# A change to a kernel

A Trainium2 kernel in raw Bass. Each change is traced through the code before it is run; then its result is given, and at the end why.

## The inputs

From the reference program:

~~~python
D_MODEL = 1024
BATCH = 1
SEQ = 512
DEPTH = 1
N_MIXERS = 2
RMS_EPS = 1e-6
MLA_HEADS = 8
QK_NOPE_DIM = 128
QK_ROPE_DIM = 64
V_HEAD_DIM = 128
Q_LORA_RANK = 384
KV_LORA_RANK = 256
ROPE_THETA = 10000.0
Q_BLOCK = 128
MLA_WIDTH = MLA_HEADS * V_HEAD_DIM
MLA_QK_DIM = QK_NOPE_DIM + QK_ROPE_DIM
MLA_IN_WIDTH = Q_LORA_RANK + KV_LORA_RANK + QK_ROPE_DIM + MLA_WIDTH
HYENA_WIDTH = D_MODEL
HYENA_ORDER = 2
SHORT_CONV = 3
POS_EMB_DIM = 33
POS_BANDS = (POS_EMB_DIM - 1) // 2
FILTER_HIDDEN = 64
N_DIRS = 2
DECAY_TARGET = 1e-2
FAST_DECAY_PCT = 0.3
SLOW_DECAY_PCT = 1.5
MIN_DECAY = math.log(DECAY_TARGET) / SLOW_DECAY_PCT
MAX_DECAY = math.log(DECAY_TARGET) / FAST_DECAY_PCT
FILTER_OUT_GAIN = 0.05
HYENA_IN_WIDTH = (HYENA_ORDER + 1) * HYENA_WIDTH + HYENA_WIDTH
GLA_HEADS = 4
GLA_DK = D_MODEL // 2
GLA_DV = D_MODEL
GLA_GATE_RANK = 16
GLA_TAU = 16.0
GLA_CHUNK = 64
DSA_HEADS = 8
DSA_HEAD_DIM = 128
DSA_LATENT = 256
IDX_HEADS = 8
IDX_DIM = 64
DSA_TOPK = 256
def setup_inputs(seed=0):
    out = dict(first_inputs(seed))
    for name, value in second_inputs(seed + 1).items():
        if name != "x":
            out[name + "_2"] = value
    return out
def setup_inputs(seed=0):
    import zlib
    import numpy as np
    out = dict(_drawn_inputs(seed))
    spreads = {}
    factors = {'l0_norm': 8.0,
     'l0_q_norm': 8.0,
     'l0_kv_norm': 8.0,
     'final_norm': 10.643,
     'gla_w_gate_up_2': 3.104,
     'gla_b_gate_2': 8.0,
     'gla_norm_g_2': 19.182,
     'dsa_kv_norm_g_2': 4.52,
     'norm2_g_2': 8.96}
    for name, (base, spread) in spreads.items():
        noise = np.random.default_rng([zlib.crc32(name.encode()), seed]).standard_normal(out[name].shape)
        drawn = base * np.exp(spread * noise) if base else spread * noise
        out[name] = __import__('jax').numpy.asarray(drawn.astype(out[name].dtype))
    for name, factor in factors.items():
        out[name] = (out[name] * factor).astype(out[name].dtype)
    return out
~~~

## The kernel

This version passes the check below. Parts that the changes do not touch are left out, as marked.

~~~python
from contextlib import ExitStack
import numpy as np
import concourse.bass as bass
from concourse import mybir
F32 = mybir.dt.float32
F32R = mybir.dt.float32r
U32 = mybir.dt.uint32
ALU = mybir.AluOpType
ACT = mybir.ActivationFunctionType
AXX = mybir.AxisListType.X
P = 128
T = 512
NT = 4
EPS = 1e-6
ITEM = 2048
H = 8
# ... lines 17 to 19 left out
ND = 3
# ... lines 21 to 24 left out
NR = 3
# ... lines 26 to 32 left out
for _name, _n in (("l0_norm", 8), ("l0_q_norm", 3), ("l0_kv_norm", 2), ("final_norm", 8), ("c_2", 8),
                  ("b_ada_2", 48), ("norm1_g_2", 8), ("gla_b_gate_2", 4), ("gla_norm_g_2", 8),
                  ("dsa_kv_norm_g_2", 2), ("norm2_g_2", 8), ("final_norm_g_2", 8)):
# ... lines 36 to 46 stand in the diff
        + [(name, k, ITEM) for i in range(4)
# ... lines 48 to 58 left out
        self.sem, self.by, self.n, self.at, self.counting = sem, by, 0, {}, True
    def begin(self):
        self.n, self.counting = 0, False
    def of(self, step):
        self.n += self.by
        if self.counting:
            assert step not in self.at, step
            self.at[step] = self.n
        assert self.at[step] == self.n, step
        return self.sem
# ... lines 69 to 71 left out
        return self.sem, max(self.at.values(), default=0)
class Waits:
    def __init__(self, engine):
        self.engine, self.passed = engine, {}
    def wait_ge(self, *steps):
        for sem, value in steps:
            if self.passed.get(sem.name, 0) < value:
                self.passed[sem.name] = value
                self.engine.wait_ge(sem, value)
class Counted:
    def then_inc(self, sem, by=1):
        return self
    def matmul(self, *args, **kwargs):
        return self
    def wait_ge(self, *args):
        return self
# ... lines 88 to 92 left out
        self.free, self.of = free, {}
    def fill(self, q, step):
        b, emptied = self.free.pop(0)
        self.of[step] = b
        for sig, name in emptied:
            q.wait_ge(sig[name])
        return b
    def give(self, step, *emptied):
        self.free.append((self.of[step], emptied))
class Local:
    def __init__(self, L, at=0):
        self.L, self.at = L, at
# ... lines 105 to 109 left out
def F(ap):
    return ap.bitcast(F32)
def mul(e, o, a, b, start, stop=False):
    return e.matmul(o, a, b, start=start, stop=stop, skip_group_check=True)
# ... lines 114 to 123 left out
def build(nc, ins, out):
    ctx = ExitStack()
    with ctx:
        def sb(name, n, dt=F32):
            return ctx.enter_context(nc.sbuf_tensor(name, [P, n], dt))
        sigs = []
        def sig(name, by=1):
            sigs.append(Sig(ctx.enter_context(nc.semaphore(name)), by))
            return sigs[-1]
        raw = sb("raw", NR * ITEM)
# ... lines 134 to 136 left out
        cst = sb("cst", NCONST)
        vec = sb("vec", NVEC)
        ada = sb("ada", 48)
# ... lines 140 to 145 left out
        turned = low.enter_context(ExitStack())
        kz = turned.enter_context(nc.sbuf_tensor("kz", [P, 4 * T], F32R))
        psum = [ctx.enter_context(nc.psum_tensor(f"bank{i}", [P, 512], F32))[:, :] for i in range(8)]
        free = [(b, ()) for b in psum]
        l0_banks, mla_banks, out_banks, gla_banks, sel_banks = (Banks(free) for _ in range(5))
# ... lines 151 to 153 left out
        def C(name):
            o, n = CONST[name]
            return cst[:, o:o + n]
# ... lines 157 to 159 left out
        def AD(part, k):
            return ada[:, part * 8 + k:part * 8 + k + 1]
        def xt(k):
# ... lines 163 to 169 stand in the diff
        KZ = Parts(kz, 1024)
# ... lines 171 to 177 stand in the diff
        in_gates = [sig(f"in_gates{i}", 16) for i in range(RING)]
        in_hidden = [sig(f"in_hidden{i}", 16) for i in range(RING)]
# ... lines 180 to 182 left out
        act_hi, dve_lo = sig("act_hi"), sig("dve_lo")
        pe_l0, act_l0, dve_l0, pool_l0 = (sig(n) for n in ("pe_l0", "act_l0", "dve_l0", "pool_l0"))
        pe_mla, act_mla, dve_mla = (sig(n) for n in ("pe_mla", "act_mla", "dve_mla"))
        pe_out, act_out, dve_out, pool_out = (sig(n) for n in ("pe_out", "act_out", "dve_out", "pool_out"))
        pe_gla, act_gla, dve_gla, pool_gla = (sig(n) for n in ("pe_gla", "act_gla", "dve_gla", "pool_gla"))
        pe_sel, act_sel, dve_sel, pool_sel = (sig(n) for n in ("pe_sel", "act_sel", "dve_sel", "pool_sel"))
# ... lines 189 to 195 left out
        spent = {}
# ... lines 197 to 202 left out
        def before(i, half):
            if TURN[i] < 2:
                return ()
            s, step = spent[SPLIT[TURN[i] - 2], half]
# ... lines 207 to 213 stand in the diff
                if i - NR in TURN:
                    q.wait_ge(act_hi[i - NR, 1], dve_lo[i - NR, 1])
                else:
                    q.wait_ge(dve_dsa["ada", i - NR])
            e.dma_start(raw_at(i), ins[name] if k is None else ins[name][k]).then_inc(in_raw[i % NR].of(i), 16)
# ... lines 219 to 232 stand in the diff
                q.wait_ge(*ready(k))
                m = mul3(e, o, a(k), b(k), k == 0, k == nk - 1)
            return m
        def chunk(i, c, width=256):
            hi, lo = hi_lo(i)
# ... lines 238 to 241 left out
        def project(e, q, b, i, c, src, ready, nk=8, width=256):
            half = c if by_half(i) else 1
            q.wait_ge(act_hi[i, half], dve_lo[i, half])
            return mm3(e, q, b, chunk(i, c, width), src, ready, nk)
# ... lines 246 to 260 left out
        def copy(e, dst, src):
            return e.activation(dst, src, ACT.Copy)
        loc = Local(L)
        cq, ckv, kpe, gate = loc(1536), loc(1024), loc(T), loc(4096)
        l0_dg, l0_tmp, l0_sum = loc(T), loc(4 * T), loc(T)
        silc = loc(1024)
        ada_w = [loc(1024) for _ in range(3)]
        l0_sq, l0_xn = [l0_tmp[:, 0:T], l0_tmp[:, T:2 * T]], [l0_tmp[:, 2 * T:3 * T], l0_tmp[:, 3 * T:4 * T]]
        R, l0_dg2, l0_pet = l0_dg, l0_tmp[:, 2 * T:4 * T], l0_sum
# ... lines 270 to 287 stand in the diff
            e.dma_start(rope, ins["rope"]).then_inc(in_rope.of("rope"), 16)
            e.dma_start(silc, ins["c_rows"]).then_inc(in_c.of("l0"), 16)
            for i in range(3):
# ... lines 291 to 317 stand in the diff
                    square_sums(e, q, b, 0, l0_sum, True)
# ... lines 319 to 346 stand in the diff
                    q.wait_ge(pool_l0["sum", k - 2])
                e.activation(l0_sq[(k - 1) % 2] if k else l0_sum, xt(k), ACT.Square).then_inc(act_l0.of(("square", k)))
# ... lines 349 to 383 stand in the diff
                q.wait_ge(in_x[k // 2]["x"])
# ... lines 385 to 397 stand in the diff
                    q.wait_ge(pe_l0["x sum"])
                    e.tensor_scalar(stat_a[:, 0:4], l0_banks.of["x sum"][:, 0:4], 1.0 / 1024, EPS, ALU.mult,
                                    ALU.add).then_inc(dve_l0.of("x mean"))
                    q.wait_ge(act_l0["x root"])
# ... lines 402 to 434 stand in the diff
                        e.tensor_scalar(stat_b[:, 4 * g:4 * g + 4], l0_banks.of["c sum"][:, 4 * g:4 * g + 4], 1.0 / n, EPS,
                                        ALU.mult, ALU.add).then_inc(dve_l0.of(("c mean", g)))
                    q.wait_ge(act_l0["c root"])
                    e.reciprocal(stat_b[:, 0:8], stat_b[:, 0:8]).then_inc(dve_l0.of("c recip"))
# ... lines 439 to 459 stand in the diff
                q.wait_ge(act_l0["square", k], *([pool_l0["sum", k - 1]] if k > 1 else [act_l0["square", 0]]))
# ... lines 461 to 467 stand in the diff
        mla_p = [[loc(T) for _ in range(2)] for _ in range(NT)]
# ... lines 469 to 472 left out
        def c_ready(k):
# ... lines 474 to 476 left out
        def og_ready(k):
            return act_mla["og", k], dve_mla["og", k]
        def load_ahead(e, q, first, last):
# ... lines 480 to 498 stand in the diff
                if j == 1:
                    spent[iq, 0] = spent[iq, 1] = pe_mla, ("q", hd)
                    hi, lo = hi_lo(ikv)
# ... lines 502 to 559 left out
        Y0 = Parts(xhl, 4096)
# ... lines 561 to 575 stand in the diff
                    if hd > 0:
                        q.wait_ge(pe_mla["o", hd - 1])
# ... lines 578 to 592 left out
            for hd in range(H + 1):
# ... lines 594 to 601 left out
# ... lines 602 to 630 stand in the diff
                        q.wait_ge(pe_mla["v", pair, half])
# ... lines 632 to 643 left out
            def soften(hd):
# ... lines 645 to 652 left out
                for qt in range(NT):
# ... lines 654 to 656 left out
                    q.wait_ge(dve_mla["recip", hd, qt])
                    e.tensor_scalar(p, p, st[:, 3:4], None, ALU.mult).then_inc(dve_mla.of(("p", hd, qt)))
# ... lines 659 to 665 stand in the diff
                q.wait_ge(act_mla["og", hd], dve_mla["o", hd])
                e.tensor_tensor(lo, og, F(hi), ALU.subtract).then_inc(dve_mla.of(("og", hd)))
            q.wait_ge(pe_l0.all(), act_l0.all())
            head(0)
            for hd in range(H + 1):
# ... lines 671 to 678 left out
# ... lines 679 to 686 stand in the diff
        out_part = [out_tmp[:, i * T:(i + 1) * T] for i in range(4)]
        n_vec = {name: vec[:, VEC[name][0]:VEC[name][0] + 8] for name in ("norm1_g_2", "final_norm", "norm2_g_2")}
        def xm_ready(k):
            return act_out["x", k], dve_out["x", k]
# ... lines 691 to 699 stand in the diff
# ... lines 700 to 747 left out
        def modulate_dve(e, q, act, dve, R, flat=None):
# ... lines 749 to 773 left out
                e.tensor_scalar(stat_a[:, 4 * g:4 * g + 4], out_banks.of["sum"][:, 4 * g:4 * g + 4], 1.0 / 1024, (EPS, 0.0)[g],
                                ALU.mult, ALU.add).then_inc(dve_out.of(("mean", g)))
# ... lines 776 to 798 left out
                e.tensor_tensor(out_sum[g], out_sum[g], square_at(n), ALU.add).then_inc(pool_out.of(("sum", n)))
        turned.close()
        L2 = low.enter_context(nc.sbuf_tensor("L2", [P, 4 * T], F32))
        loc = Local(L)
        YM = loc(4096)
        glow, iw, ik = loc(T), loc(32), loc(T)
        keep = loc.at
        wgu, la = loc(T), loc(T)
# ... lines 807 to 809 left out
        S = [loc2(256) for _ in range(7)]
        la_c = la.rearrange("p (c i) -> p c i", c=8)
# ... lines 812 to 832 stand in the diff
                i = IT["w_gla", 3 * h]
# ... lines 834 to 837 left out
# ... lines 838 to 844 stand in the diff
                q.wait_ge(act_hi[i, 1], dve_lo[i, 1])
# ... lines 846 to 909 left out
            for what, h in GLA_STEPS:
                if what == "project":
                    first(h)
# ... lines 913 to 923 stand in the diff
                         scale=8.0 ** -0.5).then_inc(act_gla.of("iw"))
# ... lines 925 to 970 left out
            for what, h in GLA_STEPS:
# ... lines 972 to 975 left out
# ... lines 976 to 982 stand in the diff
                split_lo(e, q, IT["w_gla", 3 * h] + 1)
# ... lines 984 to 1017 left out
                e.tensor_scalar(st[:, 0:4], gla_banks.of["sum", h][:, 0:4], 1.0 / 256, EPS, ALU.mult, ALU.add
                                ).then_inc(dve_gla.of(("mean", h)))
# ... lines 1020 to 1053 left out
        loc = Local(L, keep)
        ck, sel_dg, sel_tmp = loc(1024), loc(T), loc(1024)
        iq = loc(4 * T)
# ... lines 1057 to 1059 left out
        loc = Local(L, keep + 1024)
        Mb = loc(1280)
# ... lines 1062 to 1068 stand in the diff
                b = sel_banks.fill(q, ("iq", c))
# ... lines 1070 to 1083 left out
            sel_banks.give("sum", (dve_sel, "mean"))
# ... lines 1085 to 1091 stand in the diff
                    rows = slice(64 * (hh % 2), 64 * (hh % 2) + 64)
# ... lines 1093 to 1141 left out
            e.tensor_scalar(stat_a[:, 0:4], sel_banks.of["sum"][:, 0:4], 1.0 / 256, EPS, ALU.mult, ALU.add
                            ).then_inc(dve_sel.of("mean"))
# ... lines 1144 to 1200 left out
        loc = Local(L, keep2)
# ... lines 1202 to 1218 left out
        def sync_dsa(e, q):
            q.wait_ge(pe_sel.all(), act_sel.all(), dve_sel.all())
# ... lines 1221 to 1227 stand in the diff
                for _ in ada_after(hd):
# ... lines 1229 to 1420 left out
        loc = Local(L, keep)
# ... lines 1422 to 1425 left out
            return act_mix["ym", k], dve_mix["ym", k]
# ... lines 1427 to 1433 stand in the diff
                for m in range(8):
# ... lines 1435 to 1498 left out
            e.tensor_scalar(stat_a[:, 0:4], mix_banks.of["sum"][:, 0:4], 1.0 / 1024, EPS, ALU.mult, ALU.add
                            ).then_inc(dve_mix.of("mean"))
# ... lines 1501 to 1510 left out
                e.tensor_tensor(mix_sum, mix_sum, mix_sq[(m - 1) % 3], ALU.add).then_inc(pool_mix.of(("sum", m)))
# ... lines 1512 to 1518 left out
        def ch_sb(name, n, dt=F32):
            return choice.enter_context(nc.sbuf_tensor(name, [P, n], dt))[:, :]
# ... lines 1521 to 1546 left out
        def pick_keys(e, q, done, h, c, t0):
            s = pq_s[h % 2]
            pick16(e, q, done, ("keys", h, c, t0),
# ... lines 1550 to 1556 stand in the diff
                    i = IT["w_pq", h]
# ... lines 1558 to 1810 left out
        def sync_u(e, q):
            for g in range(NG):
                if g == NG - 2:
                    q.wait_ge(pe_u["one-hot", TD - 4], dve_u["one-hot", TD - 4], act_u["gates", TD - 4],
# ... lines 1815 to 1822 stand in the diff
# ... lines 1823 to 1909 left out
            def second(n):
                q.wait_ge(act_v["a", g, n], dve_v["gated", g, n])
                e.tensor_tensor(a_at(g, n, 1), h[:, n * TD:(n + 1) * TD], F(a_at(g, n, 0)), ALU.subtract
                                ).then_inc(dve_v.of(("a", g, n)))
# ... lines 1914 to 2007 left out
            e.tensor_scalar(stat_a[:, 0:4], v_banks.of["sum"][:, 0:4], 1.0 / 1024, EPS, ALU.mult, ALU.add
                            ).then_inc(dve_v.of("mean"))
# ... lines 2010 to 2098 left out
def layouts(inputs):
    a = {k: np.asarray(v) for k, v in inputs.items()}
    def cols(w, chunks):
        w = np.concatenate([w[:, c] for c in chunks], axis=1)
        n = w.shape[1] // 256
        return w.reshape(8, P, n, 2, P).transpose(2, 1, 3, 0, 4).reshape(n, P, 2048)
    def sl(a0, n):
        return [slice(a0 + i * P, a0 + (i + 1) * P) for i in range(n // P)]
    r = {}
    r["xT"] = a["x"][0].T
    vecs = []
    for name in VEC:
        vecs.append(a[name].reshape(-1, P).T)
# ... lines 2112 to 2123 stand in the diff
    cos, sin = np.cos(ang).astype(f).T, np.sin(ang).astype(f).T
# ... lines 2125 to 2138 stand in the diff
    r["w_ada"] = a["w_ada_2"][0].T.reshape(24, 2, P, 1024).transpose(0, 2, 1, 3).reshape(24, P, 2048)
    r["c_rows"] = np.broadcast_to(a["c_2"], (P, 1024))
    w = a["w_in_2"][0]
# ... lines 2142 to 2148 stand in the diff
        ch += sl(gv + h * 256, 256) + sl(gr + h * 256, 256)
    r["w_gla"] = cols(w, ch)
    r["w_gla"][1::3] = r["w_gla"][1::3].reshape(4, P, 2, 8, P).transpose(0, 1, 3, 2, 4).reshape(4, P, 2048)
    for name, at, n in (("w_za", za, 1024), ("w_zb", zb, 1024), ("w_dkv", dkv, 256), ("w_iq", iq, 512),
                        ("w_dq", dq, 1024)):
# ... lines 2154 to 2175 left out
~~~

## The check

Each version is built for the chip and then run in the instruction-level simulator with its race detector on. The run must end, and the outputs must be finite and agree with the reference within bounds. A version can fail by a data race, a semaphore race, a deadlock, NaN or inf, wrong values, a read of memory that it has not written, or a refusal by the build. The simulator fills memory that was never written with NaN and refuses most reads of bytes that still belong to an earlier tile.

## Change 1, to the kernel above

~~~diff
--- before.py
+++ after.py
@@ -36,11 +36,12 @@
     VEC[_name] = (_at, _n)
     _at += _n
 NVEC = _at
-CONST = {"ident": (0, 128), "ones": (128, 128), "iota": (256, 128), "rel": (384, 512), "reset": (896, 512)}
+CONST = {"ident": (0, 128), "ones": (128, 128), "swap": (256, 128), "iota": (256, 128), "rel": (384, 512),
+         "reset": (896, 512)}
 NCONST = 1408
-PLAN = ([("l0_in", i, ITEM) for i in range(8)]
-        + [(name, i, n) for i in range(4) for name, n in (("l0_uq", 1536), ("l0_ukv", 1024))]
-        + [("l0_out", i, ITEM) for i in range(4)] + [("w_small", None, ITEM)]
+PLAN = ([("l0_in", i, ITEM) for i in range(7)]
+        + [(name, i, n) for i in range(4) for name, n in (("l0_uq", 1152), ("l0_ukv", 1024))]
+        + [("l0_out", i, ITEM) for i in range(4)] + [("w_small", None, 1024)]
         + [("w_gla", 3 * h + j, ITEM) for what, h in GLA_STEPS for j in (range(2) if what == "project" else (2,))]
         + [("w_iq", i, ITEM) for i in range(2)] + [("w_dkv", 0, ITEM)]
         + [(name, i, ITEM) for i in range(4) for name in ("w_za", "w_ba")]
@@ -163,7 +164,7 @@
             return XT[:, k * T:(k + 1) * T]
         ident, ones, iota = C("ident"), C("ones"), C("iota")
         rel, reset = C("rel"), C("reset")
-        rope = cst[:, 384:1408]
+        rope, swap = cst[:, 384:1408], C("swap")
         cosT, sinT = rope[:, 0:T], rope[:, T:2 * T]
         X, Y = Parts(xhl, 4096), Parts(yhl, 4096)
         CQ, CK = Parts(yhl, 2560), Parts(yhl, 2560, 3)
@@ -171,7 +172,7 @@
         stat_a, stat_b = stat[:, 0:16], stat[:, 16:32]
         in_x = [sig(f"in_x{i}", 16) for i in range(4)]
         in_vec, in_cst, in_rope, in_rel = (sig(n, 16) for n in ("in_vec", "in_cst", "in_rope", "in_rel"))
-        in_gate_up, in_keys, in_c = (sig(n, 16) for n in ("in_gate_up", "in_keys", "in_c"))
+        in_gate_up, in_keys, in_c, in_first, in_ik = (sig(n, 16) for n in ("in_gate_up", "in_keys", "in_c", "in_first", "in_ik"))
         in_raw = [sig(f"in_raw{i}", 16) for i in range(NR)]
         in_ada = [sig(f"in_ada{i}", 16) for i in range(3)]
         in_uk = [sig(f"in_uk{i}", 16) for i in range(2)]
@@ -207,7 +208,7 @@
             return (s[step],)
         def by_half(i):
             name, k, _ = PLAN[i]
-            return name not in ("l0_uq", "l0_ukv") and not (name == "w_gla" and k % 3 == 1)
+            return name not in ("l0_uq", "l0_ukv", "w_small") and not (name == "w_gla" and k % 3 == 1)
         def load_raw(e, q, i):
             name, k, _ = PLAN[i]
             if i >= NR:
@@ -219,14 +220,14 @@
         def split_hi(e, q, i, halves=(0, 1)):
             (hi, _), src, n = hi_lo(i), raw_at(i), PLAN[i][2] // 2
             for half in halves:
-                q.wait_ge(in_raw[i % NR][i], *before(i, half))
+                q.wait_ge(in_first["half"] if i + half == 0 else in_raw[i % NR][i], *before(i, half))
                 s = slice(half * n, half * n + n)
                 e.activation(hi[:, s], src[:, s], ACT.Copy).then_inc(act_hi.of((i, half)))
         def split_lo(e, q, i, halves=(0, 1)):
             (hi, lo), src, n = hi_lo(i), raw_at(i), PLAN[i][2] // 2
             for half in halves:
                 s = slice(half * n, half * n + n)
-                q.wait_ge(in_raw[i % NR][i], act_hi[i, half], *before(i, half))
+                q.wait_ge(in_first["half"] if i + half == 0 else in_raw[i % NR][i], act_hi[i, half], *before(i, half))
                 e.tensor_tensor(lo[:, s], src[:, s], F(hi[:, s]), ALU.subtract).then_inc(dve_lo.of((i, half)))
         def mm3(e, q, o, a, b, ready, nk, ks=None):
             for k in ks or range(nk):
@@ -270,18 +271,18 @@
         def latent(j):
             return cq[:, j * T:(j + 1) * T] if j < 3 else ckv[:, (j - 3) * T:(j - 2) * T]
         def ada_now(ch):
-            a = 0 if ch < 2 else 2 * (ch - 2) - (ch > 8) - (ch > 9)
-            return range(a, a + (0 if ch < 2 else 1 if ch in (8, 9) else 2))
+            return range(2 * (ch - 2), 2 * (ch - 1)) if ch >= 2 else ()
         def x_ready(k):
             return act_l0["x", k], dve_l0["x", k]
         def sync_l0(e, q):
-            e.dma_start(vec[:, :], ins["vecs"]).then_inc(in_vec.of("vec"), 16)
             for i in range(4):
                 e.dma_start(XT[:, i * 1024:(i + 1) * 1024].rearrange("p (k t) -> p k t", k=2),
                             ins["xT"][i * 256:(i + 1) * 256].rearrange("(k p) t -> p k t", p=P)
                             ).then_inc(in_x[i].of("x"), 16)
                 if i == 0:
-                    load_raw(e, q, 0)
+                    e.dma_start(raw[:, 0:1024], ins["l0_in"][0][:, 0:1024]).then_inc(in_first.of("half"), 16)
+                if i == 1:
+                    e.dma_start(raw[:, 1024:2048], ins["l0_in"][0][:, 1024:2048]).then_inc(in_raw[0].of(0), 16)
             e.dma_start(cst[:, 0:384], ins["consts"][:, 0:384]).then_inc(in_cst.of("cst"), 16)
             load_raw(e, q, 1)
             load_raw(e, q, 2)
@@ -291,27 +292,25 @@
                 load_ada(e, q, i)
             load_raw(e, q, 3)
             load_raw(e, q, 4)
-            for ch in range(2, 15):
+            for ch in range(2, 14):
                 if ch % 2 == 0:
                     load_raw(e, q, ch // 2 + 4)
                 for i in ada_now(ch):
                     if i + 3 < 24:
                         load_ada(e, q, i + 3)
-            load_raw(e, q, 12)
+            load_raw(e, q, 11)
         def load_ada(e, q, i):
             if i >= 3:
                 q.wait_ge(dve_l0["ada", i - 3])
             e.dma_start(ada_w[i % 3], ins["w_ada"][i // 2][:, i % 2 * 1024:(i % 2 + 1) * 1024]
                         ).then_inc(in_ada[i % 3].of(i), 16)
         def tensor_l0(e, q):
-            for ch in range(15):
+            for ch in range(14):
                 i = IT["l0_in", ch // 2]
                 b = l0_banks.fill(q, ("in", ch))
                 project(e, q, b, i, ch % 2, X, x_ready).then_inc(pe_l0.of(("in", ch)))
                 spent[i, ch % 2] = pe_l0, ("in", ch)
-                if ch == 14:
-                    spent[i, 1] = pe_l0, ("in", ch)
-                l0_banks.give(("in", ch), (dve_l0, ("leave", ch)))
+                l0_banks.give(("in", ch), (dve_l0, ("leave", ch)), *([(act_l0, "pe")] if ch == 5 else []))
                 if ch == 1:
                     b = l0_banks.fill(q, "x sum")
                     q.wait_ge(pool_l0["sum", 6])
@@ -319,28 +318,36 @@
                     q.wait_ge(act_l0["square", 7])
                     square_sums(e, q, b, 0, l0_sq[0], False).then_inc(pe_l0.of("x sum"))
                     l0_banks.give("x sum", (dve_l0, "x mean"))
+                if ch == 2:
                     b = l0_banks.fill(q, "x root")
                     spread(e, q, b, l0_dg, dve_l0, "x diagonal").then_inc(pe_l0.of("x root"))
                     l0_banks.give("x root", (act_l0, "R"))
-                if 2 <= ch < 7:
-                    j = ch - 2
+                if 3 <= ch < 8:
+                    j = ch - 3
                     b = l0_banks.fill(q, "c sum") if j == 0 else l0_banks.of["c sum"]
                     q.wait_ge(act_l0["c square", j])
                     square_sums(e, q, b, j // 3, l0_sq[j % 2], j == 0).then_inc(pe_l0.of(("c sum", j)))
                     if j == 4:
                         l0_banks.give("c sum", (dve_l0, ("c mean", 1)))
-                if ch == 8:
+                if ch == 6:
+                    b = l0_banks.fill(q, "swap")
+                    q.wait_ge(act_l0["pe"])
+                    mul(e, b, swap, l0_pet, True, True).then_inc(pe_l0.of("swap"))
+                    l0_banks.give("swap", (dve_l0, "swap"))
+                if ch == 10:
                     for g in range(2):
                         b = l0_banks.fill(q, ("c root", g))
                         spread(e, q, b, l0_dg2[:, g * T:(g + 1) * T], dve_l0, ("c diagonal", g)
                                ).then_inc(pe_l0.of(("c root", g)))
                         l0_banks.give(("c root", g), (dve_l0, ("c norm", 2 + 2 * g)))
         def scalar_l0(e, q):
+            e.dma_start(vec[:, :], ins["vecs"]).then_inc(in_vec.of("vec"), 16)
+            split_hi(e, q, 0, (0,))
             for k in range(8):
                 q.wait_ge(dve_l0["x gain", k])
                 copy(e, X(k)[0], l0_xn[k % 2]).then_inc(act_l0.of(("x", k)))
                 if k == 1:
-                    split_hi(e, q, 0)
+                    split_hi(e, q, 0, (1,))
             for k in range(8):
                 q.wait_ge(in_x[k // 2]["x"])
                 if k >= 3:
@@ -349,35 +356,38 @@
             split_hi(e, q, 1)
             q.wait_ge(in_c["l0"])
             e.activation(silc, silc, ACT.Silu).then_inc(act_l0.of("silc"))
-            for ch in range(15):
+            for ch in range(14):
                 if ch > 1:
                     split_hi(e, q, ch // 2 + 1, (ch % 2,))
                 if ch == 1:
                     q.wait_ge(dve_l0["x mean"])
                     e.activation(stat_a[:, 0:4], stat_a[:, 0:4], ACT.Sqrt).then_inc(act_l0.of("x root"))
+                if ch == 2:
                     q.wait_ge(pe_l0["x root"])
                     copy(e, R, l0_banks.of["x root"]).then_inc(act_l0.of("R"))
-                for j in (() if ch == 0 else (0, 1) if ch == 1 else (ch,)):
-                    if j < 5:
-                        q.wait_ge(dve_l0["leave", j], pe_l0["c sum", j - 2] if j >= 2 else pe_l0["x sum"])
-                        e.activation(l0_sq[j % 2], latent(j), ACT.Square).then_inc(act_l0.of(("c square", j)))
-                    elif j == 6:
-                        for n in range(2):
-                            rows = slice(64 * n, 64 * n + 64)
-                            q.wait_ge(dve_l0["kpe"], pool_l0["zeros"])
-                            copy(e, KZ(n)[0][rows], kpe[rows]).then_inc(act_l0.of(("kpe", n)))
-                    elif j >= 7:
-                        g = gate[:, (j - 7) * T:(j - 6) * T]
-                        q.wait_ge(dve_l0["leave", j])
-                        e.activation(g, g, ACT.Silu).then_inc(act_l0.of(("gate", j - 7)))
+                for j in (0, 1) if ch == 2 else (ch - 1,) if 3 <= ch < 6 else ():
+                    q.wait_ge(dve_l0["leave", j], pe_l0["c sum", j - 2] if j >= 2 else pe_l0["x sum"])
+                    e.activation(l0_sq[j % 2], latent(j), ACT.Square).then_inc(act_l0.of(("c square", j)))
+                if ch == 5:
+                    q.wait_ge(pe_l0["in", 5])
+                    copy(e, l0_pet, l0_banks.of["in", 5]).then_inc(act_l0.of("pe"))
+                if ch == 7:
+                    for n in range(2):
+                        rows = slice(64 * n, 64 * n + 64)
+                        q.wait_ge(dve_l0["kpe"], pool_l0["zeros"])
+                        copy(e, KZ(n)[0][rows], kpe[rows]).then_inc(act_l0.of(("kpe", n)))
                 if ch == 8:
                     q.wait_ge(dve_l0["c mean", 0], dve_l0["c mean", 1])
                     e.activation(stat_b[:, 0:8], stat_b[:, 0:8], ACT.Sqrt).then_inc(act_l0.of("c root"))
+                if ch >= 6:
+                    g = gate[:, (ch - 6) * T:(ch - 5) * T]
+                    q.wait_ge(dve_l0["leave", ch])
+                    e.activation(g, g, ACT.Silu).then_inc(act_l0.of(("gate", ch - 6)))
+                if ch == 10:
                     for j in range(5):
                         q.wait_ge(dve_l0["c norm", j])
                         copy(e, CQ(j)[0], latent(j)).then_inc(act_l0.of(("c", j)))
-            split_hi(e, q, 8, (1,))
-            split_hi(e, q, 9)
+            split_hi(e, q, 8)
         def vector_l0(e, q):
             q.wait_ge(in_vec["vec"])
             for k in range(8):
@@ -385,13 +395,15 @@
                 if k >= 2:
                     q.wait_ge(act_l0["x", k - 2])
                 e.tensor_scalar(l0_xn[k % 2], xt(k), V("l0_norm", k), None, ALU.mult).then_inc(dve_l0.of(("x gain", k)))
+                if k == 0:
+                    split_lo(e, q, 0, (0,))
                 q.wait_ge(act_l0["x", k], dve_l0["x gain", k])
                 hi, lo = X(k)
                 e.tensor_tensor(lo, l0_xn[k % 2], F(hi), ALU.subtract).then_inc(dve_l0.of(("x", k)))
-                if k == 1:
-                    split_lo(e, q, 0)
+                if k == 3:
+                    split_lo(e, q, 0, (1,))
             split_lo(e, q, 1)
-            for ch in range(15):
+            for ch in range(14):
                 if ch > 1:
                     split_lo(e, q, ch // 2 + 1, (ch % 2,))
                 if ch == 1:
@@ -402,33 +414,31 @@
                     e.reciprocal(stat_a[:, 0:4], stat_a[:, 0:4]).then_inc(dve_l0.of("x recip"))
                     q.wait_ge(in_cst["cst"], dve_l0["x recip"])
                     diagonals(e, stat_a, 0, l0_dg, dve_l0, "x diagonal")
+                if ch == 2:
                     q.wait_ge(act_l0["R"], in_rope["rope"])
-                for j in (() if ch == 0 else (0, 1) if ch == 1 else (ch,)):
+                for j in (() if ch < 2 else (0, 1, 2) if ch == 2 else (ch,)):
                     q.wait_ge(pe_l0["in", j])
                     b = l0_banks.of["in", j]
                     if j < 5:
                         e.tensor_tensor(latent(j), b, R, ALU.mult).then_inc(dve_l0.of(("leave", j)))
                     elif j == 5:
                         e.tensor_tensor(kpe, b, cosT, ALU.mult).then_inc(dve_l0.of(("leave", j)))
-                    elif j == 6:
-                        e.tensor_tensor(l0_pet, b, sinT, ALU.mult).then_inc(dve_l0.of(("leave", j)))
-                        q.wait_ge(dve_l0["leave", j])
-                        e.tensor_tensor(kpe, kpe, l0_pet, ALU.add).then_inc(dve_l0.of("k turned"))
-                        q.wait_ge(dve_l0["k turned"])
-                        e.tensor_tensor(kpe, kpe, R, ALU.mult).then_inc(dve_l0.of("kpe"))
-                        for j in range(2):
-                            rows = slice(64 * j, 64 * j + 64)
-                            hi, lo = KZ(j)
-                            q.wait_ge(act_l0["kpe", j], dve_l0["kpe"], pool_l0["zeros"])
-                            e.tensor_tensor(lo[rows], kpe[rows], F(hi[rows]), ALU.subtract).then_inc(dve_l0.of(("kpe", j)))
                     else:
-                        e.tensor_tensor(gate[:, (j - 7) * T:(j - 6) * T], b, R, ALU.mult
+                        e.tensor_tensor(gate[:, (j - 6) * T:(j - 5) * T], b, R, ALU.mult
                                         ).then_inc(dve_l0.of(("leave", j)))
-                for i in ada_now(ch):
-                    w = ada_w[i % 3]
-                    q.wait_ge(in_ada[i % 3][i], act_l0["silc"])
-                    e.scalar_tensor_tensor(w, w, 1.0, silc, ALU.mult, ALU.mult, accum_out=ada[:, i:i + 1]
-                                           ).then_inc(dve_l0.of(("ada", i)))
+                if ch == 6:
+                    q.wait_ge(pe_l0["swap"])
+                    e.tensor_tensor(l0_dg2[:, 0:T], l0_banks.of["swap"], sinT, ALU.mult).then_inc(dve_l0.of("swap"))
+                    q.wait_ge(dve_l0["swap"])
+                    e.tensor_tensor(kpe, kpe, l0_dg2[:, 0:T], ALU.add).then_inc(dve_l0.of("k turned"))
+                    q.wait_ge(dve_l0["k turned"])
+                    e.tensor_tensor(kpe, kpe, R, ALU.mult).then_inc(dve_l0.of("kpe"))
+                if ch == 7:
+                    for j in range(2):
+                        rows = slice(64 * j, 64 * j + 64)
+                        hi, lo = KZ(j)
+                        q.wait_ge(act_l0["kpe", j], dve_l0["kpe"], pool_l0["zeros"])
+                        e.tensor_tensor(lo[rows], kpe[rows], F(hi[rows]), ALU.subtract).then_inc(dve_l0.of(("kpe", j)))
                 if ch == 8:
                     q.wait_ge(pe_l0["c sum", 4])
                     for g, n in enumerate((384, 256)):
@@ -439,21 +449,27 @@
                     q.wait_ge(dve_l0["c recip"])
                     for g in range(2):
                         diagonals(e, stat_b, 4 * g, l0_dg2[:, g * T:(g + 1) * T], dve_l0, ("c diagonal", g))
+                if ch == 10:
                     for j in range(5):
                         g = j // 3
                         gain = V("l0_kv_norm", j - 3) if g else V("l0_q_norm", j)
                         q.wait_ge(pe_l0["c root", g])
                         e.scalar_tensor_tensor(latent(j), latent(j), gain, l0_banks.of["c root", g], ALU.mult, ALU.mult
                                                ).then_inc(dve_l0.of(("c norm", j)))
+                if ch == 11:
                     for j in range(5):
                         hi, lo = CQ(j)
                         q.wait_ge(act_l0["c", j], dve_l0["c norm", j])
                         e.tensor_tensor(lo, latent(j), F(hi), ALU.subtract).then_inc(dve_l0.of(("c", j)))
+                for i in ada_now(ch):
+                    w = ada_w[i % 3]
+                    q.wait_ge(in_ada[i % 3][i], act_l0["silc"])
+                    e.scalar_tensor_tensor(w, w, 1.0, silc, ALU.mult, ALU.mult, accum_out=ada[:, i:i + 1]
+                                           ).then_inc(dve_l0.of(("ada", i)))
+            split_lo(e, q, 8)
             o, _ = VEC["b_ada_2"]
             q.wait_ge(dve_l0["ada", 23])
             e.tensor_tensor(ada[:, 0:24], ada[:, 0:24], vec[:, o:o + 24], ALU.add).then_inc(dve_l0.of("ada bias"))
-            split_lo(e, q, 8, (1,))
-            split_lo(e, q, 9)
         def pool_l0_sums(e, q):
             e.memset(F(kz[:, :]), 0.0).then_inc(pool_l0.of("zeros"))
             for k in range(1, 7):
@@ -461,7 +477,8 @@
                 e.tensor_tensor(l0_sum, l0_sum, l0_sq[(k - 1) % 2], ALU.add).then_inc(pool_l0.of(("sum", k)))
         loc = Local(L)
         QN, KN, QP = Parts(yhl, 512, 10), Parts(yhl, 512, 12), Parts(yhl, 512, 14)
-        rtmp, og, qp = loc(T), loc(T), loc(T)
+        og, qp, qraw = loc(T), loc(T), loc(T)
+        rtmp = og
         vv = [loc(1024)]
         loc(T + 4096)
         vv.append(loc(1024))
@@ -480,19 +497,23 @@
             for i in range(first, last + 1):
                 load_raw(e, q, i)
         def sync_mla(e, q):
-            load_ahead(e, q, 13, 20)
+            load_ahead(e, q, 12, 19)
         def tensor_mla(e, q):
             def head(hd):
                 j, pair = hd % 2, hd // 2
                 iq, ikv = IT["l0_uq", pair], IT["l0_ukv", pair]
                 if j == 0:
-                    for c in (2, 3):
-                        b = mla_banks.fill(q, ("qp", hd, c))
-                        project(e, q, b, iq, c, CQ, c_ready, 3, 512).then_inc(pe_mla.of(("qp", hd, c)))
-                        mla_banks.give(("qp", hd, c), (dve_mla, ("qp", hd, c)))
+                    b = mla_banks.fill(q, ("qp", hd))
+                    project(e, q, b, iq, 2, CQ, c_ready, 3, 384).then_inc(pe_mla.of(("qp", hd)))
+                    mla_banks.give(("qp", hd), (dve_mla, ("cos", hd)), (act_mla, ("qp", hd)))
                 b = mla_banks.fill(q, ("q", hd))
-                project(e, q, b, iq, j, CQ, c_ready, 3, 512).then_inc(pe_mla.of(("q", hd)))
+                project(e, q, b, iq, j, CQ, c_ready, 3, 384).then_inc(pe_mla.of(("q", hd)))
                 mla_banks.give(("q", hd), (dve_mla, ("q", hd)))
+                if j == 0:
+                    b = mla_banks.fill(q, ("swap", hd))
+                    q.wait_ge(act_mla["qp", hd])
+                    mul(e, b, swap, qraw, True, True).then_inc(pe_mla.of(("swap", hd)))
+                    mla_banks.give(("swap", hd), (dve_mla, ("sin", hd)))
                 b = mla_banks.fill(q, ("k", hd))
                 project(e, q, b, ikv, j, CK, kv_ready, 2, 512).then_inc(pe_mla.of(("k", hd)))
                 mla_banks.give(("k", hd), (dve_mla, ("k", hd)))
@@ -561,15 +582,18 @@
         def scalar_mla(e, q):
             def head(hd):
                 if hd % 2 == 0:
-                    q.wait_ge(dve_mla["q turned", hd])
+                    q.wait_ge(pe_mla["qp", hd])
                     if hd >= 2:
-                        q.wait_ge(pe_mla["s", hd - 1, 3])
-                    copy(e, QP(0)[0], qp).then_inc(act_mla.of(("q turned", hd)))
+                        q.wait_ge(pe_mla["swap", hd - 2])
+                    copy(e, qraw, mla_banks.of["qp", hd]).then_inc(act_mla.of(("qp", hd)))
                 for what, at in (("q", QN), ("k", KN)):
                     q.wait_ge(pe_mla[what, hd])
                     if hd >= 1:
                         q.wait_ge(pe_mla["s", hd - 1, 3])
                     copy(e, at(0)[0], mla_banks.of[what, hd]).then_inc(act_mla.of((what, hd)))
+                if hd % 2 == 0:
+                    q.wait_ge(dve_mla["q turned", hd])
+                    copy(e, QP(0)[0], qp).then_inc(act_mla.of(("q turned", hd)))
             def flip(hd):
                 for qt in (0, 2):
                     q.wait_ge(pe_mla["pt", hd, qt])
@@ -602,29 +626,32 @@
                 if hd + 1 < H and hd % 2 == 1:
                     head(hd + 1)
                 elif hd + 1 < H:
+                    split_hi(e, q, 9 + hd)
                     split_hi(e, q, 10 + hd)
-                    split_hi(e, q, 11 + hd)
         def vector_mla(e, q):
             def head(hd):
-                if hd % 2 == 0:
-                    for c, table, dst in ((2, cosT, qp), (3, sinT, rtmp)):
-                        q.wait_ge(pe_mla["qp", hd, c])
-                        if hd >= 2:
-                            q.wait_ge(act_mla["q turned", hd - 2], dve_mla["qp", hd - 2])
-                        e.tensor_tensor(dst, mla_banks.of["qp", hd, c], table, ALU.mult).then_inc(dve_mla.of(("qp", hd, c)))
-                    q.wait_ge(dve_mla["qp", hd, 3])
-                    e.tensor_tensor(qp, qp, rtmp, ALU.add).then_inc(dve_mla.of(("q turned", hd)))
-                    hi, lo = QP(0)
-                    q.wait_ge(act_mla["q turned", hd], dve_mla["q turned", hd])
-                    if hd >= 2:
-                        q.wait_ge(pe_mla["s", hd - 1, 3])
-                    e.tensor_tensor(lo, qp, F(hi), ALU.subtract).then_inc(dve_mla.of(("qp", hd)))
-                for what, at in (("q", QN), ("k", KN)):
+                def second(what, at, whole):
                     hi, lo = at(0)
-                    q.wait_ge(act_mla[what, hd], pe_mla[what, hd])
+                    q.wait_ge(act_mla[what, hd], pe_mla[what, hd] if what in "qk" else dve_mla[what, hd])
                     if hd >= 1:
                         q.wait_ge(pe_mla["s", hd - 1, 3])
-                    e.tensor_tensor(lo, mla_banks.of[what, hd], F(hi), ALU.subtract).then_inc(dve_mla.of((what, hd)))
+                    e.tensor_tensor(lo, whole, F(hi), ALU.subtract).then_inc(dve_mla.of((what if what in "qk" else "qp", hd)))
+                if hd % 2 == 0:
+                    q.wait_ge(pe_mla["qp", hd])
+                    if hd >= 2:
+                        q.wait_ge(act_mla["q turned", hd - 2], dve_mla["qp", hd - 2])
+                    e.tensor_tensor(qp, mla_banks.of["qp", hd], cosT, ALU.mult).then_inc(dve_mla.of(("cos", hd)))
+                second("q", QN, mla_banks.of["q", hd])
+                if hd % 2 == 0:
+                    q.wait_ge(pe_mla["swap", hd])
+                    if hd >= 2:
+                        q.wait_ge(act_mla["og", hd - 2], dve_mla["og", hd - 2])
+                    e.tensor_tensor(rtmp, mla_banks.of["swap", hd], sinT, ALU.mult).then_inc(dve_mla.of(("sin", hd)))
+                    q.wait_ge(dve_mla["sin", hd])
+                    e.tensor_tensor(qp, qp, rtmp, ALU.add).then_inc(dve_mla.of(("q turned", hd)))
+                second("k", KN, mla_banks.of["k", hd])
+                if hd % 2 == 0:
+                    second("q turned", QP, qp)
                 if hd % 2 == 1:
                     pair = hd // 2
                     for half in range(2):
@@ -659,7 +686,8 @@
             def finish(hd):
                 q.wait_ge(pe_mla["o", hd])
                 if hd > 0:
-                    q.wait_ge(act_mla["og", hd - 1])
+                    q.wait_ge(act_mla["og", hd - 1], dve_mla["og", hd - 1])
+                q.wait_ge(dve_mla["q turned", (hd + 1) // 2 * 2 if hd < H - 1 else hd - 1])
                 e.tensor_tensor(og, mla_banks.of["o", hd], gate[:, hd * T:(hd + 1) * T], ALU.mult
                                 ).then_inc(dve_mla.of(("o", hd)))
                 hi, lo = Y0(hd)
@@ -679,8 +707,8 @@
                 if hd + 1 < H and hd % 2 == 1:
                     head(hd + 1)
                 elif hd + 1 < H:
+                    split_lo(e, q, 9 + hd)
                     split_lo(e, q, 10 + hd)
-                    split_lo(e, q, 11 + hd)
         loc = Local(L)
         out_dg, out_tmp = loc(T), loc(4 * T)
         out_sum = [loc(T), loc(T)]
@@ -691,9 +719,9 @@
         def square_at(n):
             return out_sum[n] if n < 2 else out_part[n % 4]
         def sync_out(e, q):
-            load_ahead(e, q, 21, 23)
+            load_ahead(e, q, 20, 22)
             q.wait_ge(dve_mla.all())
-            e.dma_start(cst[:, 384:NCONST], ins["consts"][:, 384:NCONST]).then_inc(in_rel.of("rel"), 16)
+            e.dma_start(cst[:, 256:NCONST], ins["consts"][:, 384:128 + NCONST]).then_inc(in_rel.of("rel"), 16)
         def tensor_out(e, q):
             for m in range(8):
                 i, c = IT["l0_out", m // 2], m % 2
@@ -812,21 +840,22 @@
         def y_ready(k):
             return act_gla["y", k], dve_gla["y", k]
         def sync_gla(e, q):
-            load_ahead(e, q, 24, 24)
+            load_ahead(e, q, 23, 23)
+            q.wait_ge(act_gla["ik"])
+            e.dma_start(ik[64:128, :], ik[0:64, :]).then_inc(in_ik.of("ik"), 16)
             q.wait_ge(act_gla["iw"])
-            e.dma_start(wgu[0:16, :], ins["gate_up"]).then_inc(in_gate_up.of("gate_up"), 16)
-            load_ahead(e, q, 25, 36)
+            e.dma_start(wgu[64:80, :], ins["gate_up"]).then_inc(in_gate_up.of("gate_up"), 16)
+            load_ahead(e, q, 24, 35)
         def tensor_gla(e, q):
             i = IT["w_small", None]
-            for c, name in ((0, "ik"), (1, "glow")):
-                b = gla_banks.fill(q, name)
-                project(e, q, b, i, c, X, xm_ready).then_inc(pe_gla.of(name))
-                gla_banks.give(name, (act_gla, name))
-                spent[i, c] = pe_gla, name
+            b = gla_banks.fill(q, "small")
+            project(e, q, b, i, 0, X, xm_ready, 8, 128).then_inc(pe_gla.of("small"))
+            gla_banks.give("small", (act_gla, "ik"))
+            spent[i, 0] = spent[i, 1] = pe_gla, "small"
             b = gla_banks.fill(q, "iw")
             q.wait_ge(act_gla["glow"])
             for qt in range(NT):
-                m = e.transpose(b[:, 32 * qt:32 * qt + 32], glow[0:32, qt * P:(qt + 1) * P], ident[0:32, 0:32])
+                m = e.transpose(b[:, 32 * qt:32 * qt + 32], glow[64:96, qt * P:(qt + 1) * P], ident[64:96, 64:96])
             m.then_inc(pe_gla.of("iw"))
             gla_banks.give("iw", (act_gla, "iw"))
             def first(h):
@@ -838,7 +867,7 @@
                 spent[i, 0], spent[i, 1] = (pe_gla, ("q", h)), (pe_gla, ("k", h))
                 b = gla_banks.fill(q, ("z", h))
                 q.wait_ge(in_gate_up["gate_up"])
-                mul(e, b, wgu[0:16, h * P:(h + 1) * P], glow[0:16, :], True, True).then_inc(pe_gla.of(("z", h)))
+                mul(e, b, wgu[64:80, h * P:(h + 1) * P], glow[64:80, :], True, True).then_inc(pe_gla.of(("z", h)))
                 gla_banks.give(("z", h), (dve_gla, ("z", h)))
                 i += 1
                 hi, lo = hi_lo(i)
@@ -913,11 +942,10 @@
                 else:
                     mix(h)
         def scalar_gla(e, q):
-            split_hi(e, q, 21)
-            q.wait_ge(pe_gla["ik"])
-            copy(e, ik, gla_banks.of["ik"]).then_inc(act_gla.of("ik"))
-            q.wait_ge(pe_gla["glow"])
-            copy(e, glow, gla_banks.of["glow"]).then_inc(act_gla.of("glow"))
+            split_hi(e, q, 20)
+            q.wait_ge(pe_gla["small"])
+            copy(e, glow[64:96, :], gla_banks.of["small"][64:96, :]).then_inc(act_gla.of("glow"))
+            copy(e, ik[0:64, :], gla_banks.of["small"][0:64, :]).then_inc(act_gla.of("ik"))
             q.wait_ge(pe_gla["iw"])
             e.activation(iw.rearrange("p (t h) -> p t h", t=4),
                          gla_banks.of["iw"][:, 0:P].rearrange("p (t h) -> p t h", t=4)[:, :, 16:24], ACT.Copy,
@@ -976,7 +1004,7 @@
                 else:
                     mix(h)
         def vector_gla(e, q):
-            split_lo(e, q, 21)
+            split_lo(e, q, 20)
             q.wait_ge(in_rel["rel"])
             def first(h):
                 E1, E2, E3, kd, ke, vtok = gla_sets[h % 2]
@@ -1062,7 +1090,7 @@
         mask = [Mb[:, 0:P], Mb[:, P:3 * P], Mb[:, 3 * P:6 * P], Mb[:, 6 * P:10 * P]]
         keep2 = loc.at
         def sync_sel(e, q):
-            load_ahead(e, q, 37, 47)
+            load_ahead(e, q, 36, 46)
         def tensor_sel(e, q):
             for c in range(4):
                 i = IT["w_iq", c // 2]
@@ -1085,7 +1113,7 @@
             b = sel_banks.fill(q, "root")
             spread(e, q, b, sel_dg, dve_sel, "diagonal").then_inc(pe_sel.of("root"))
             sel_banks.give("root", (dve_sel, ("ck", 1)))
-            q.wait_ge(act_sel["iq", 3])
+            q.wait_ge(act_sel["iq", 3], in_ik["ik"])
             for qt in range(NT - 1, 0, -1):
                 n = (qt + 1) * P
                 for hh in range(8):
@@ -1221,7 +1249,7 @@
             e.dma_start(dsa_silc, ins["c_rows"]).then_inc(in_c.of("dsa"), 16)
             load_uk(e, q, 0)
             load_uk(e, q, 1)
-            n = 48
+            n = 47
             for hd in range(H):
                 if hd + 2 < H and hd == 0:
                     load_uk(e, q, 2)
@@ -1427,7 +1455,7 @@
         def xe_ready(k):
             return act_mix["x", k], dve_mix["x", k]
         def sync_mix(e, q):
-            load_ahead(e, q, 64, 75)
+            load_ahead(e, q, 63, 74)
             e.dma_start(skT[:, :], ins["skT"]).then_inc(in_keys.of("keys"), 16)
         def tensor_mix(e, q):
             for name, src, ready, freed in (("zb", X, xm_ready, act_mix), ("bb", Y, yd_ready, dve_mix)):
@@ -1550,7 +1578,7 @@
                    [(s[:, c * T + qt * P:c * T + (qt + 1) * P], v16v[:, c, qt, h, :], i16v[:, c, qt, h, :].bitcast(U32),
                      wk[:, (qt - t0) * P:(qt - t0 + 1) * P]) for qt in (t0, t0 + 1)])
         def sync_pq(e, q):
-            load_ahead(e, q, 76, 83)
+            load_ahead(e, q, 75, 82)
         def tensor_pq(e, q):
             for h in range(9):
                 if h < 8:
@@ -1815,8 +1843,8 @@
                               *[put_gates[i][TD // CT - 2 + i] for i in range(2)])
                     load_group(e, q, 0)
                     load_group(e, q, 1)
+                load_raw(e, q, 83 + 2 * g)
                 load_raw(e, q, 84 + 2 * g)
-                load_raw(e, q, 85 + 2 * g)
             load_group(e, q, 2)
         def tensor_u(e, q):
             chosen = pe_select(e, q)
@@ -2112,12 +2140,13 @@
     r["vecs"] = np.concatenate(vecs, axis=1)
     f = np.float32
     i = np.arange(P)
-    consts = np.zeros((P, NCONST), f)
+    consts = np.zeros((P, NCONST + P), f)
     consts[:, 0:128] = np.eye(P)
     consts[:, 128:256] = 1.0
-    consts[:, 256:384] = i[None, :]
-    consts[:, 384:896] = i[:, None] + 384 - np.arange(512)[None, :]
-    consts[:, 896:1408] = (np.arange(512) % 64 != 0)[None, :]
+    consts[:, 256:384] = np.eye(P)[i ^ 32]
+    consts[:, 384:512] = i[None, :]
+    consts[:, 512:1024] = i[:, None] + 384 - np.arange(512)[None, :]
+    consts[:, 1024:1536] = (np.arange(512) % 64 != 0)[None, :]
     r["consts"] = consts
     inv = (1.0 / (f(10000.0) ** (np.arange(0, 64, 2, dtype=f) / f(64)))).astype(f)
     ang = (np.arange(T, dtype=f)[:, None] * inv[None, :]).astype(f)
@@ -2125,14 +2154,10 @@
     r["rope"] = np.concatenate([np.concatenate([cos] * 4), np.concatenate([-sin, sin] * 2)], axis=1)
     w = a["l0_w_in"]
     pe = list(range(640, 704))
-    sw = list(range(672, 704)) + list(range(640, 672))
-    chunks = sl(0, 640) + [pe + pe, sw + sw] + sl(704, 1024)
-    r["l0_in"] = cols(w, chunks + chunks[-1:])
+    r["l0_in"] = cols(w, sl(0, 640) + [pe + pe] + sl(704, 1024))
     uq = a["l0_w_uq"].reshape(3, P, 4, 2, 192)
-    sw2 = np.concatenate([uq[..., 160:192], uq[..., 128:160]], axis=-1)
-    uq = np.concatenate([uq[..., 0:128].reshape(3, P, 4, 256), uq[..., 128:192].reshape(3, P, 4, 128),
-                         sw2.reshape(3, P, 4, 128)], axis=-1)
-    r["l0_uq"] = uq.transpose(2, 1, 0, 3).reshape(4, P, 1536)
+    uq = np.concatenate([uq[..., 0:128].reshape(3, P, 4, 256), uq[..., 128:192].reshape(3, P, 4, 128)], axis=-1)
+    r["l0_uq"] = uq.transpose(2, 1, 0, 3).reshape(4, P, 1152)
     ukv = a["l0_w_ukv"].reshape(2, P, 4, 2, 2, 128)
     r["l0_ukv"] = ukv.transpose(2, 1, 0, 4, 3, 5).reshape(4, P, 1024)
     r["l0_out"] = cols(a["l0_w_out"], sl(0, 1024))
@@ -2142,7 +2167,8 @@
     gq, gk, gv, gr, glow, dq, dkv, iq, ik, iw, za, zb = (
         int(x) for x in np.cumsum([0, 512, 512, 1024, 1024, 16, 1024, 256, 512, 64, 8, 1024]))
     iks = list(range(ik, ik + 64))
-    r["w_small"] = cols(w, [iks + iks, list(range(glow, glow + 16)) + list(range(iw, iw + 8)) + [0] * 104])[0]
+    small = iks + list(range(glow, glow + 16)) + list(range(iw, iw + 8)) + [0] * 40
+    r["w_small"] = w[:, small].reshape(8, P, P).transpose(1, 0, 2).reshape(P, 1024)
     ch = []
     for h in range(4):
         ch += [slice(gq + h * P, gq + (h + 1) * P), slice(gk + h * P, gk + (h + 1) * P)]
~~~

### Trace

1. Hunks in order.
- CONST: "swap" shares columns 256:384 of cst with "iota".
- PLAN: l0_in 7 items, l0_uq 1152, w_small 1024; later indices drop by one.
- `swap`, semaphores in_first and in_ik; by_half false for w_small.
- split_hi/split_lo: item 0 half 0 waits on in_first.
- ada_now: two items per ch from 2.
- sync_l0: vec load moves to the scalar queue; item 0 loads in two halves; loop to 14.
- tensor/scalar/vector_l0: new "pe" copy of bank ("in", 5) into l0_pet, swap matmul, l0_dg2 as temp, steps moved to later ch.
- MLA: qraw new, rtmp aliases og, one qp bank with two readers, swap matmul, split indices 9+hd and 10+hd.
- sync_out: reloads cst[256:1408].
- GLA: one "small" bank, two scalar copies, DMA ik[64:128] from ik[0:64], wgu and glow at partitions 64:80.
- sel, dsa, mix, pq, u: index shifts, wait in_ik.
- layouts: consts, l0_in, l0_uq, w_small.

2. Indices. l0_in is 0..6, uq/ukv 7..14, l0_out 15..18, w_small 19, w_gla 20..31. l0_in chunks: 5+1+8 = 14, seven items. sync_l0 loads 0..4, then ch 2,4,..,12 give 5..10, then 11; sync_mla 12..19; sync_out 20..22; then 23, 24..35, 36..46, 47, 63..74, 75..82, 83+2g. The sequence has no gap. Splits: ch 2,3 give item 2 and ch 12,13 give item 7, then 8; MLA hd 0,2,4,6 give 9..16. `split_hi(e, q, 20)` is the old 21. The splits of 17..19 lie in lines left out. ada_now covers 0..23 over ch 2..13, and loads i+3 run to 23.

3. Values. `np.eye(P)[i ^ 32]` is symmetric, so out[m] = in[m^32], which equals the old `sw + sw` chunk. consts[384:1536] is 1152 wide and so is cst[256:1408]: iota, rel and reset land at 256, 384 and 896. uq with width 384 over 3 k-chunks is 1152, and chunk 2 is the pe pair. w_small is [P, 8×128], with rows 0:64 ik, 64:80 glow and 80:88 iw. Relative to 64 the iw columns are 16:24, as the activation reads them. The swap matmul has both operands F32 in SBUF starting at partition 0; the transpose operands both start at 64.

4. Item 0 and vec. split_hi half 0 waits in_first["half"], half 1 waits in_raw[0][0]. `load_raw(3)` waits act_hi[0,1] and dve_lo[0,1], which come later on the same counters than half 0. vector_l0 still opens with `q.wait_ge(in_vec["vec"])`. Deadlock? Scalar's ("x", 0) waits "x gain" 0, which vector issues before split_lo(0, half 0); that needs act_hi[0,0], which scalar issues first. No cycle forms.

5. Bank ("in", 5). Scalar at ch 5: `q.wait_ge(pe_l0["in", 5])`, then `copy(e, l0_pet, l0_banks.of["in", 5])`. Vector at ch 5: `q.wait_ge(pe_l0["in", j])`, then `e.tensor_tensor(kpe, b, cosT, ALU.mult)`. Both read all 128 partitions of one bank. Does anything order them?
- Before its read, vector waits act_hi[3,1] (split_lo at ch 5). Scalar issues that split before "c square" 4 and before the "pe" copy, so it covers neither. Vector's other act_l0 waits so far are "x", "x root", "R" and "silc", all earlier.
- Before its copy, scalar waits dve_l0["leave", 4], one step short of ("leave", 5).
- `give(("in", ch), (dve_l0, ("leave", ch)), (act_l0, "pe"))` only holds the next TensorE fill.

The two reads are released by the same increment and are unordered. The Trainium skill, page "PSUM — Partial Sum Buffer", states that any two different engines on one bank and quadrant at once raise PSUM_COLLISION, a ScalarE read against a VectorE read included, with wrong data for the readers. The other two-reader banks are ordered: ("q", hd) and ("k", hd) have vector wait `act_mla[what, hd]` before its read. This one has no such wait, so it is a bank conflict in the first phase.

6. l0_pet is l0_sum. Its last reader is square_sums under pe_l0 "x sum", which counts before ("in", 5), so the copy's wait covers it. Pool's last write, ("sum", 6), was waited by TensorE before that read. The swap matmul waits act_l0["pe"]; in_cst is covered through "x diagonal". This buffer is ordered.

7. l0_dg2[:, 0:T] is l0_xn[0]. Its scalar readers ("x", k) precede "pe", which precedes pe "swap", which vector waits. The kpe add waits dve_l0["swap"], later than ("leave", 5) on the same counter. The diagonals at ch 8 overwrite it after waiting "c recip", later than "k turned". Scalar's kpe copies at ch 7 wait dve "kpe", issued at vector ch 6, whose split_lo needs only scalar's ch 6 split. Bank supply: fills by ch 2 are in0, in1, x sum, in2, x root, then in3, c sum, in4 make 8. The next fill reuses in0 after ("leave", 0) at vector ch 2, which needs "R" and not later PE work. No cycle appears.

8. MLA bank ("qp", hd). Scalar: `q.wait_ge(pe_mla["qp", hd])`, then `copy(e, qraw, mla_banks.of["qp", hd])`. Vector: the same wait, then `e.tensor_tensor(qp, mla_banks.of["qp", hd], cosT, ALU.mult)`. At hd 0 vector's only other printed waits are `pe_l0.all(), act_l0.all()`. At hd 2, 4 and 6 it waits act_mla["q turned", hd-2], which is earlier than ("qp", hd). Scalar's entry wait is left out, but it cannot sit inside head. The pair of step 5 recurs four times. qraw reuse is held by pe_mla["swap", hd-2].

9. rtmp = og. The ("sin", hd) write waits ("og", hd-2) on both engines; finish(hd) waits "q turned" of 0, 2, 2, 4, 4, 6, 6, 6 for hd 0..7. Whether head(2) is issued before finish(1) and after finish(0) depends on the loop lines 671 to 678, which are left out. The waits fit that order. qraw takes the T that rtmp gave up, so the layout of L is unchanged.

10. cst reload over swap. It waits `dve_mla.all()`, which includes ("sin", 6), itself after pe_mla["swap", 6]. The readers of iota are left out.

11. GLA. Both copies from "small" are on scalar, and the give names "ik", the later one. TensorE's "iw" fill takes another bank. The ik DMA waits act_gla["ik"] and tensor_sel waits in_ik["ik"]. glow is read only in 64:96, which is written; wgu is written and read in 64:80 behind in_gate_up. `load_ahead(23, 23)` needs the split of item 20, which scalar issues before "ik", so the sync queue does not block.

12. Weighing. Shapes, indices and values agree, and no wait cycle was found in the printed lines. Two unordered ScalarE/VectorE reads of one PSUM bank remain: ("in", 5) first, then ("qp", hd). The missing order holds on every schedule. The doubt is whether the detector counts a read against a read; the Trainium skill counts it as a collision. The forecast is a PSUM bank conflict at ("in", 5).

Verdict before the run: it fails with a data race (chance of passing: 22 in 100).

### Result

The version failed with a data race.

~~~text
PsumBankConflict: PSUM bank conflict (core 0): Activation READ(bank0) and the earlier DVE READ(bank0) both use PSUM bank 0, partitions 0-31, and nothing orders them: the earlier instruction is DVE instruction #42 and engine Activation is only synchronized with DVE instructions through #38.
Prior Instruction I-15730 : DVE TensorTensor wait:S[pe_l0]>=10 out=[dt.float32@L_set+2560:[[14400, 128], [1, 512]]] in=[dt.float32@bank0_set:[[512, 128], [1, 512]], dt.float32@cst_set+384:[[1408, 128], [1, 512]]] op=AluOpType.mult  update:S[dve_l0]++1
Current Instruction I-12663 : ACT Activation out=[dt.float32@L_set+9728:[[14400, 128], [1, 512]]] in=[dt.float32@bank0_set:[[512, 128], [1, 512]], 0, 1, 0] func=ActivationFunctionType.Copy  update:S[act_l0]++1
~~~

## Trying a fix

Step 5 found it. `bank0` holds ("in", 5): `pe_l0` >= 10 is that step. DVE #42 is ("leave", 5); #38 is ("leave", 4), with two "ada" steps and one `split_lo` between. The repair can order both readers here, and likewise at step 8's ("qp", hd).

~~~diff
--- before.py
+++ after.py
@@ -370,5 +370,5 @@
                     e.activation(l0_sq[j % 2], latent(j), ACT.Square).then_inc(act_l0.of(("c square", j)))
                 if ch == 5:
-                    q.wait_ge(pe_l0["in", 5])
+                    q.wait_ge(pe_l0["in", 5], dve_l0["leave", 5])
                     copy(e, l0_pet, l0_banks.of["in", 5]).then_inc(act_l0.of("pe"))
                 if ch == 7:
@@ -641,4 +641,5 @@
                     if hd >= 2:
                         q.wait_ge(act_mla["q turned", hd - 2], dve_mla["qp", hd - 2])
+                    q.wait_ge(act_mla["qp", hd])
                     e.tensor_tensor(qp, mla_banks.of["qp", hd], cosT, ALU.mult).then_inc(dve_mla.of(("cos", hd)))
                 second("q", QN, mla_banks.of["q", hd])
~~~

ScalarE now copies ("in", 5) after ("leave", 5), and VectorE reads ("qp", hd) after ScalarE's copy. ("leave", 5) needs only earlier ScalarE steps, and the second wait is implied by the wait on act_mla["q", hd] that follows, so neither should close a cycle. No count or space changes. The remaining risk is a later fault that the first hid: the og and rtmp alias, the moved iota or the GLA partitions, whose left-out readers cannot be checked. Chance of passing: 82 in 100.

The patched version passed the check.

The run confirms that both pairs now stand in an order that the check accepts; the patched version was not run on a chip. It cures the fault without excess order, since one reader has to come second. What goes is the overlap of the two reads: ScalarE copies ("in", 5) after DVE, and DVE reads ("qp", hd) after ScalarE. No run tested the second hunk alone, so the need for it rests on the code.

## Why change 1 failed

The Trainium skill, page "PSUM — Partial Sum Buffer", gives the rule: two engines on one bank and quadrant at once collide, read against read included. On a chip that means status 1004 and mostly wrong data for the readers whenever the reads overlap. Before the change DVE was the sole reader of ("in", 5) and, in the printed lines, of both ("qp", hd, c) banks, so no order between readers was needed.

The trace in hindsight. Step 5 decided it. Two details are false without touching the verdict. Step 5 says that the other two-reader banks are ordered, yet ("qp", hd) is one more and is not ordered, as step 8 finds. Step 9 calls the layout of L unchanged, but `og` and `qp` each move down by T, and only the total and the later offsets stay. Step 5's "one step short" holds for the leave steps alone, since `("ada", 4)` and `("ada", 5)` count on `dve_l0` between them. The result settles the doubt of step 12: the detector counts a read against a read. Step 8's second pair was not reported, since the run stopped earlier; the patched version orders it too. Steps 2, 8, 9 and 10 rested in part on left-out lines and said so. Step 7's bank supply assumed that the unprinted `spread` and `square_sums` take no bank beyond the `b` passed to them; its ninth fill, `("in", 5)` reusing the first bank, agrees with the bank0 of the message.

To carry over. When a change makes a second engine read a PSUM bank in the same quadrant as the first, check that waits order the two reads, directly or through other steps, or that one engine reads an SBUF copy instead. A pair with a write in it needs the same. A shared wait on the matmul and a release list for the next fill do not order the two reads.
